# A change to a kernel

A Trainium2 kernel in Tile for eight cores. Each change is traced through the code before it is run; then its result is given, and at the end why.

## The reference

~~~python
import jax, jax.numpy as jnp
from jax import lax
import numpy as np
D_MODEL = 2048
BATCH = 1
SEQ = 256
DEPTH = 1
GDN_HEADS = 16
GDN_HEAD_K = 128
GDN_HEAD_V = 128
GDN_CONV = 4
GDN_CHUNK = 64
QK_W = GDN_HEADS * GDN_HEAD_K
V_W = GDN_HEADS * GDN_HEAD_V
SC_WIDTH = 2048
SC_CONV = 3
D_FF = -(-8 * D_MODEL // (3 * 256)) * 256
EPS = 1e-6
IN_SIZES = (QK_W, QK_W, V_W, V_W, GDN_HEADS, GDN_HEADS, SC_WIDTH, SC_WIDTH, SC_WIDTH, D_MODEL, D_MODEL)
IN_WIDTH = sum(IN_SIZES)
kernel_name = "hybrid_gdn_shortconv_gated_merge"
def rms_norm(x, g):
    xf = x.astype(jnp.float32)
    y = xf * lax.rsqrt(jnp.mean(xf * xf, axis=-1, keepdims=True) + EPS)
    return (y * g.astype(jnp.float32)).astype(x.dtype)
def l2_norm(x):
    return x * lax.rsqrt(jnp.sum(x * x, axis=-1, keepdims=True) + EPS)
def partition(t, sizes):
    out, start = [], 0
    for s in sizes:
        out.append(t[..., start:start + s])
        start += s
    return out
def causal_dwconv(x, w):
    K = w.shape[0]
    T = x.shape[1]
    xp = jnp.pad(x, ((0, 0), (K - 1, 0), (0, 0)))
    y = xp[:, 0:T] * w[0]
    for i in range(1, K):
        y = y + xp[:, i:i + T] * w[i]
    return y
def gated_delta_chunked(q, k, v, g, beta):
    Bn, T, H, Dk = q.shape
    Dv = v.shape[-1]
    C = GDN_CHUNK
    N = T // C
    def to_chunks(t):
        t = jnp.moveaxis(t, 2, 1)
        return t.reshape(t.shape[:2] + (N, C) + t.shape[3:])
    q, k, v, g, beta = map(to_chunks, (q * (Dk ** -0.5), k, v, g, beta))
    g = jnp.cumsum(g, axis=-1)
    causal = jnp.tril(jnp.ones((C, C), dtype=bool))
    strict = jnp.tril(jnp.ones((C, C), dtype=bool), -1)
    decay = jnp.exp(jnp.where(causal, g[..., :, None] - g[..., None, :], -jnp.inf))
    k_beta = k * beta[..., None]
    a_low = jnp.where(strict, jnp.einsum('bhnid,bhnjd->bhnij', k_beta, k) * decay, 0.0)
    t_mat = a_low + jnp.eye(C, dtype=a_low.dtype)
    rhs = jnp.concatenate([v * beta[..., None], k_beta * jnp.exp(g)[..., None]], axis=-1)
    sol = lax.linalg.triangular_solve(t_mat, rhs, left_side=True, lower=True, unit_diagonal=True)
    u, w = sol[..., :Dv], sol[..., Dv:]
    attn_intra = jnp.einsum('bhnid,bhnjd->bhnij', q, k) * decay
    q_dec = q * jnp.exp(g)[..., None]
    g_last = g[..., -1]
    k_dec = k * jnp.exp(g_last[..., None] - g)[..., None]
    def step(S, xs):
        q_c, k_c, u_c, w_c, attn_c, gl_c = xs
        v_new = u_c - jnp.einsum('bhcd,bhdv->bhcv', w_c, S)
        o = jnp.einsum('bhcd,bhdv->bhcv', q_c, S) + jnp.einsum('bhij,bhjv->bhiv', attn_c, v_new)
        S = S * jnp.exp(gl_c)[..., None, None] + jnp.einsum('bhcd,bhcv->bhdv', k_c, v_new)
        return S, o
    xs = tuple(jnp.moveaxis(t, 2, 0) for t in (q_dec, k_dec, u, w, attn_intra, g_last))
    S0 = jnp.zeros((Bn, H, Dk, Dv), dtype=jnp.float32)
    _, o = lax.scan(step, S0, xs)
    o = jnp.moveaxis(o, 0, 2).reshape(Bn, H, T, Dv)
    return jnp.moveaxis(o, 1, 2)
def gdn_branch(q, k, v, z, b, a, conv_w, A_log, dt_bias, norm_g):
    Bn, T, _ = q.shape
    dtype = q.dtype
    qkv = jax.nn.silu(causal_dwconv(jnp.concatenate([q, k, v], axis=-1), conv_w))
    q, k, v = partition(qkv.astype(jnp.float32), (QK_W, QK_W, V_W))
    q = l2_norm(q.reshape(Bn, T, GDN_HEADS, GDN_HEAD_K))
    k = l2_norm(k.reshape(Bn, T, GDN_HEADS, GDN_HEAD_K))
    v = v.reshape(Bn, T, GDN_HEADS, GDN_HEAD_V)
    beta = jax.nn.sigmoid(b.astype(jnp.float32))
    g = -jnp.exp(A_log.astype(jnp.float32)) * jax.nn.softplus(a.astype(jnp.float32) + dt_bias.astype(jnp.float32))
    o = gated_delta_chunked(q, k, v, g, beta)
    o = rms_norm(o, norm_g) * jax.nn.silu(z.reshape(Bn, T, GDN_HEADS, GDN_HEAD_V).astype(jnp.float32))
    return o.reshape(Bn, T, V_W).astype(dtype)
def setup_float32(seed: int = 0) -> dict:
    key = jax.random.key(0)
    ks = jax.random.split(key, 17)
    L = DEPTH
    nrm = lambda k, shape, fan_in: jax.random.normal(k, shape, jnp.float32) * (fan_in ** -0.5)
    gain = lambda k, shape: 1.0 + 0.02 * jax.random.normal(k, shape, jnp.float32)
    return {
        "x": jax.random.normal(ks[0], (BATCH, SEQ, D_MODEL), jnp.float32),
        "ln_mix_g": gain(ks[1], (L, D_MODEL)),
        "w_in": nrm(ks[2], (L, D_MODEL, IN_WIDTH), D_MODEL),
        "conv_qkv_w": nrm(ks[3], (L, GDN_CONV, 2 * QK_W + V_W), GDN_CONV),
        "A_log": jnp.log(jax.random.uniform(ks[4], (L, GDN_HEADS), jnp.float32, 1.0, 16.0)),
        "dt_bias": 0.1 * jax.random.normal(ks[5], (L, GDN_HEADS), jnp.float32),
        "gdn_norm_g": gain(ks[6], (L, GDN_HEAD_V)),
        "w_proj_a": nrm(ks[7], (L, V_W, D_MODEL), V_W),
        "conv_sc_w": nrm(ks[8], (L, SC_CONV, SC_WIDTH), SC_CONV),
        "w_proj_b": nrm(ks[9], (L, SC_WIDTH, D_MODEL), SC_WIDTH),
        "w_out": nrm(ks[10], (L, D_MODEL, D_MODEL), D_MODEL),
        "ln_ffn_g": gain(ks[11], (L, D_MODEL)),
        "w_gate": nrm(ks[12], (L, D_MODEL, D_FF), D_MODEL),
        "w_up": nrm(ks[13], (L, D_MODEL, D_FF), D_MODEL),
        "w_down": nrm(ks[14], (L, D_FF, D_MODEL), D_FF),
        "ln_final_g": gain(ks[15], (D_MODEL,)),
    }
def reference_float32(x, ln_mix_g, w_in, conv_qkv_w, A_log, dt_bias, gdn_norm_g, w_proj_a, conv_sc_w,
              w_proj_b, w_out, ln_ffn_g, w_gate, w_up, w_down, ln_final_g):
    h = x
    for l in range(DEPTH):
        xn = rms_norm(h, ln_mix_g[l])
        proj = jnp.einsum('btd,de->bte', xn, w_in[l])
        q, k, v, z, b, a, sc_b, sc_c, sc_h, gate_a, gate_b = partition(proj, IN_SIZES)
        o_a = gdn_branch(q, k, v, z, b, a, conv_qkv_w[l], A_log[l], dt_bias[l], gdn_norm_g[l])
        o_b = sc_b * causal_dwconv(sc_c * sc_h, conv_sc_w[l])
        merged = (jax.nn.sigmoid(gate_a) * jnp.einsum('btv,vd->btd', o_a, w_proj_a[l])
                  + jax.nn.sigmoid(gate_b) * jnp.einsum('btc,cd->btd', o_b, w_proj_b[l]))
        h = h + jnp.einsum('btd,de->bte', merged, w_out[l])
        hn = rms_norm(h, ln_ffn_g[l])
        ff = jax.nn.silu(jnp.einsum('btd,df->btf', hn, w_gate[l])) * jnp.einsum('btd,df->btf', hn, w_up[l])
        h = h + jnp.einsum('btf,fd->btd', ff, w_down[l])
    return rms_norm(h, ln_final_g)
_drawn_inputs = setup_float32
def setup_float32(seed=0):
    import zlib
    import numpy as np
    out = dict(_drawn_inputs(seed))
    spreads = {}
    factors = {'dt_bias': 8.0, 'gdn_norm_g': 8.0, 'ln_ffn_g': 4.446, 'ln_final_g': 2.748}
    for name, (base, spread) in spreads.items():
        noise = np.random.default_rng([zlib.crc32(name.encode()), seed]).standard_normal(out[name].shape)
        drawn = base * np.exp(spread * noise) if base else spread * noise
        out[name] = __import__('jax').numpy.asarray(drawn.astype(out[name].dtype))
    for name, factor in factors.items():
        out[name] = (out[name] * factor).astype(out[name].dtype)
    return out
def setup_inputs():
    return {k: jnp.asarray(v).astype(jnp.bfloat16) for k, v in setup_float32(0).items()}
def reference(**inputs):
    out = reference_float32(**{k: v.astype(jnp.float32) for k, v in inputs.items()})
    return jax.tree.map(lambda v: v.astype(jnp.bfloat16), out)
~~~

## The kernel

This version passes the check below.

~~~python
import numpy as np
import ml_dtypes
import concourse.bass as bass
from concourse import mybir
AX = ("core_a", "core_b", "hbm")
BF = mybir.dt.bfloat16
F32 = mybir.dt.float32
AF = mybir.ActivationFunctionType
OP = mybir.AluOpType
AXX = mybir.AxisListType.X
D = 2048
KT = 16
EPS = 1e-6
GROUPS = [list(range(8))]
def input_shard_spec():
    col = (None, None, AX)
    return {
        "w_proj_a": col,
        "w_proj_b": col,
        "w_out": col,
        "w_gate": col,
        "w_up": col,
        "w_down": col,
        "conv_sc_w": col,
        "A_log": (None, AX),
        "dt_bias": (None, AX),
        "ln_ffn_g": (None, AX),
        "ln_final_g": (AX,),
    }
def _consts():
    i = np.arange(128)
    cols = []
    cols.append(np.eye(128))
    cols.append(np.ones((128, 128)))
    cols.append((i[:, None] <= i[None, :]) * 1.0)
    cols.append(np.where(i[:, None] <= i[None, :], 0.0, -1e30))
    low = lambda m: -1.0 * (
        (i[:, None] // (2 * m) == i[None, :] // (2 * m))
        & ((i[:, None] // m) % 2 == 1)
        & ((i[None, :] // m) % 2 == 0)
    )
    cols.append(low(1).T)
    for m in (2, 4, 8, 16, 32, 64):
        cols.append(low(m))
    return np.concatenate(cols, axis=1).astype(ml_dtypes.bfloat16)
def kernel(tc, ins, outs):
    nc = tc.nc
    out = outs[0]
    V, A, G, PE, SP = nc.vector, nc.scalar, nc.gpsimd, nc.tensor, nc.sync
    x = ins["x"][0]
    w_in = ins["w_in"][0]
    wa, wb, wo = ins["w_proj_a"][0], ins["w_proj_b"][0], ins["w_out"][0]
    wg, wu, wd = ins["w_gate"][0], ins["w_up"][0], ins["w_down"][0]
    cdram = nc.inline_tensor(_consts(), name="gdn_consts")
    import contextlib
    es = contextlib.ExitStack()
    with es, nc.allow_non_contiguous_dma(reason="small parameter loads"), nc.allow_low_precision(reason="bf16 operands"):
        per = es.enter_context(tc.sbuf_pool(name="per", bufs=1))
        wpool = es.enter_context(tc.sbuf_pool(name="w8", bufs=6))
        def P(shape, dt, name):
            return per.tile(shape, dt, name=name)
        wgu = P([128, KT, 1408], BF, "wgu")
        ex = [P([128, 8, 2, 128], BF, f"ex{i}") for i in range(6)]
        ob_all, oa_all, mg_all = ex[0:2], ex[2:4], ex[4:6]
        h_all = [P([128, 8, 256], BF, f"h_all{h}") for h in range(2)]
        s_all = [P([128, 8, 2], BF, f"s_all{h}") for h in range(4)]
        cst = P([128, 11, 128], BF, "cst")
        ident, ones, utri, negm, nm1T = (cst[:, k, :] for k in range(5))
        nmask = {m: cst[:, 5 + k, :] for k, m in enumerate((2, 4, 8, 16, 32, 64))}
        xT_own = P([128, 2, 256], BF, "xT_own")
        vec = P([128, 49], F32, "vec")
        gmix, cw, csc, ng, gffn = vec[:, 0:16], vec[:, 16:40], vec[:, 40:46], vec[:, 46:47], vec[:, 47:49]
        gfin = P([128, 256], BF, "gfin")
        hT = [P([128, 2, 128], F32, f"hT{h}") for h in range(2)]
        htok = [P([128, 256], F32, f"htok{h}") for h in range(2)]
        tga = P([128, 2, 256], F32, "tga")
        tgb = P([128, 2, 256], F32, "tgb")
        hpay = [P([128, 256], BF, f"hpay{h}") for h in range(2)]
        mpay = [P([128, 2, 128], BF, f"mpay{h}") for h in range(2)]
        rbc = [P([128, 128], F32, f"rbc{h}") for h in range(2)]
        mhalf = P([128, 4], F32, "mhalf")
        phalf = P([128, 2, 2], F32, "phalf")
        V.memset(mhalf[:], -0.5)
        V.memset(phalf[:], 0.5)
        stA = es.enter_context(contextlib.ExitStack())
        ccA = stA.enter_context(tc.collective(
            replica_groups=GROUPS,
            shared_outs=[t[:] for t in (*ex, *h_all, *s_all)],
            sems=20))
        semA = iter(ccA.sems)
        def rsqrt(dst, src, eps, scale=1.0):
            V.tensor_scalar(dst, src, scale, eps, OP.mult, OP.add)
            return G.tensor_tensor(dst, dst, mhalf[:, 0:dst.shape[1]], op=OP.pow)
        def dep(later, earlier, cls):
            tc.add_manual_dep(later.ins, earlier.ins.name,
                              mybir.DependencyInfo(cls, mybir.DependencyReason.DATA), reason="kernel order")
        def after(later, earlier):
            dep(later, earlier, mybir.DependencyClass.NoSync)
        stream = []
        def wdma(dst, src, ahead=5):
            i = SP.dma_start(out=dst, in_=src)
            if len(stream) >= ahead:
                dep(i, stream[-ahead], mybir.DependencyClass.Sync)
            stream.append(i)
            return i
        def hilo(dst, src):
            V.tensor_scalar(dst[:, 0:1], src, EPS / 8, None, OP.add)
            return V.scalar_tensor_tensor(dst[:, 1:2], src, EPS / 8, dst[:, 0:1], OP.add, OP.subtract)
        def rms(dst, src):
            V.reduce_sum(dst[:], src[:], axis=mybir.AxisListType.XY)
            G.tensor_tensor(dst[:], dst[:], mhalf[:, 0:1], op=OP.pow)
        def allgather(cc, sem, dst, src, pat):
            inc = cc.remote_dma_broadcast_einops(dst, src, remote_sem=sem, repeat=pat)
            cc.wait_inc(sem, inc, acquire=[dst])
        with contextlib.ExitStack() as early:
            ep = early.enter_context(tc.sbuf_pool(name="early", bufs=1))
            def E(shape, dt, name):
                return ep.tile(shape, dt, name=name)
            def T2(shape, name):
                return ep.tile(shape, F32, name=name, tag="f2", bufs=4)
            def T1(shape, name):
                return ep.tile(shape, BF, name=name, tag="b1", bufs=3)
            xt = wpool.tile([128, 2, D], BF, name="xt", tag="w8")
            xnT = E([128, KT, 256], BF, "xnT")
            wab = E([128, KT, 32], BF, "wab")
            warm = T1([128, 512], "warm")
            V.memset(warm[:], 0.0)
            def load_x(c):
                SP.dma_start(out=xt[:, :, c * 512:(c + 1) * 512],
                             in_=x[:, c * 512:(c + 1) * 512].rearrange("(a p) f -> p a f", p=128))
            load_x(0)
            load_x(1)
            vrowA = E([16, 128], BF, "vrowA")
            vrowB = E([9, 128], BF, "vrowB")
            cvr = E([4, 3, 256], BF, "cvr")
            alog = E([128, 2], BF, "alog")
            dtb = E([128, 2], BF, "dtb")
            cv3 = cdram[:, :].rearrange("p (k c) -> p k c", c=128)
            A.dma_start(out=cst[:, 0:2, :], in_=cv3[:, 0:2, :])
            A.dma_start(out=vrowA[:], in_=ins["ln_mix_g"][0].rearrange("(k p) -> k p", p=128))
            pid = nc.partition_id()
            G.dma_start(out=cvr[:], in_=ins["conv_qkv_w"][0].rearrange("t (s e) -> t s e", s=3)[:, :, bass.ds(pid * 256, 256)])
            G.dma_start(out=alog[:], in_=ins["A_log"][0].partition_broadcast(128))
            G.dma_start(out=dtb[:], in_=ins["dt_bias"][0].partition_broadcast(128))
            G.dma_start(out=vrowB[0:6, :], in_=ins["conv_sc_w"][0].rearrange("t (h c) -> (t h) c", h=2))
            G.dma_start(out=vrowB[6:7, :], in_=ins["gdn_norm_g"][:, :])
            G.dma_start(out=vrowB[7:9, :], in_=ins["ln_ffn_g"][0].rearrange("(h c) -> h c", h=2))
            G.dma_start(out=gfin[:], in_=ins["ln_final_g"][:].partition_broadcast(128))
            xo = E([128, 2, 256], BF, "xo")
            def load_sq(src, name):
                t = wpool.tile([128, KT, 256], BF, name=name, tag="w8")
                for qd in range(4):
                    wdma(t[:, qd * 4:(qd + 1) * 4, :], src[qd * 512:(qd + 1) * 512, :].rearrange("(k p) c -> p k c", p=128))
                return t
            def load_in(off, name):
                return load_sq(w_in[:, bass.ds(pid * 256 + off, 256)], name)
            w_k = wpool.tile([128, KT, 256], BF, name="w_k", tag="w8")
            for qd in range(4):
                wdma(w_k[:, qd * 4:(qd + 1) * 4, :], w_in[qd * 512:(qd + 1) * 512, bass.ds(pid * 256 + 2048, 256)].rearrange("(k p) c -> p k c", p=128))
                if qd < 2:
                    load_x(qd + 2)
            wdma(wab[:], w_in[:, 8192:8224].rearrange("(k p) c -> p k c", p=128))
            w_v = load_in(4096, "w_v")
            wdma(cst[:, 2:, :], cv3[:, 2:, :])
            w_q = load_in(0, "w_q")
            w_z = load_in(6144, "w_z")
            wdma(xo[:], x[:, bass.ds(pid * 256, 256)].rearrange("(a p) f -> p a f", p=128))
            w_ga = load_in(14368, "w_ga")
            w_c = load_in(8224 + 2048, "w_c")
            w_h = load_in(8224 + 4096, "w_h")
            w_b = load_in(8224, "w_b")
            w_gb = load_in(14368 + 2048, "w_gb")
            w_pa = load_sq(wa, "w_pa")
            w_pb = load_sq(wb, "w_pb")
            w_o = load_sq(wo, "w_o")
            GOFF = (0, 512, 1024)
            for blk, wdt in ((0, 256), (1, 256), (2, 192)):
                for gu, src in ((0, wg), (1, wu)):
                    o = GOFF[blk] + gu * wdt
                    for qd in range(4):
                        wdma(wgu[:, qd * 4:(qd + 1) * 4, o:o + wdt],
                             src[qd * 512:(qd + 1) * 512, blk * 256:blk * 256 + wdt].rearrange("(k p) c -> p k c", p=128),
                             2)
            ps1 = early.enter_context(tc.psum_pool(name="psA", bufs=1))
            def proj_ps(name):
                return ps1.tile([128, 2, 256], F32, name=name, tag="proj", bufs=3)
            def big_ps(name, shape=(128, 4, 128), dt=F32):
                return ps1.tile(list(shape), dt, name=name, tag="big", bufs=3)
            def inv_ps(name, a, shape):
                return ps1.tile(list(shape), F32, name=name, tag=f"inv{a}", bufs=1)
            tsl = lambda a: slice(a * 128, (a + 1) * 128)
            A.preload_act_table_set("natural_log_exp_and_others")
            wps = proj_ps("wps")
            for i in range(6):
                PE.matmul(wps[:].rearrange("p a t -> p (a t)"), warm[:, 0:128], warm[:], start=True, stop=True)
            gps0 = big_ps("gps0", (128, 16), BF)
            PE.transpose(gps0[:], vrowA[:], ident[0:16, 0:16])
            V.tensor_copy(gmix, gps0[:])
            for c in range(4):
                tp = big_ps("tpx", (128, 4, 256), BF)
                for k in range(4):
                    for a in range(2):
                        PE.transpose(tp[:, k, tsl(a)], xt[:, a, (c * 4 + k) * 128:(c * 4 + k + 1) * 128], ident)
                if c % 2 == 0:
                    V.tensor_tensor(xnT[:, c * 4:c * 4 + 4, :], tp[:], gmix[:, c * 4:c * 4 + 4].unsqueeze(2).to_broadcast([128, 4, 256]), OP.mult)
                else:
                    for k in range(4):
                        A.activation(xnT[:, c * 4 + k, :], tp[:, k, :], AF.Copy, scale=gmix[:, c * 4 + k:c * 4 + k + 1])
            ss = E([128, 2, 4], F32, "ss")
            rs = E([128, 2], F32, "rs")
            junkA = T1([128, 512], "junkA")
            junkV = T1([128, 512], "junkV")
            for c in range(4):
                sl = slice(c * 512, (c + 1) * 512)
                V.scalar_tensor_tensor(junkV[:], xt[:, 0, sl], 1.0, xt[:, 0, sl], OP.mult, OP.mult, accum_out=ss[:, 0, c:c + 1])
                A.activation(junkA[:], xt[:, 1, sl], AF.Square, accum_out=ss[:, 1, c:c + 1])
            V.reduce_sum(rs[:], ss[:], axis=AXX)
            pw = rsqrt(rs[:], rs[:], EPS, 1.0 / D)
            rb = E([128, 256], F32, "rb")
            rb2 = E([128, 256], F32, "rb2")
            def row_broadcast(dst, src, n):
                dgf = T2([128, n, 128], "dgf")
                dg = T1([128, 2, n, 128], "dg")
                for i in range(n):
                    V.tensor_scalar(dgf[:, i, :], ident, src[:, i:i + 1], None, OP.mult)
                V.tensor_copy(dg[:, 0], dgf[:])
                V.tensor_tensor(dg[:, 1], dgf[:], dg[:, 0], OP.subtract)
                rp = big_ps("rp", (128, n * 128))
                for i in range(2):
                    PE.matmul(rp[:], ones, dg[:, i].rearrange("p n t -> p (n t)"), start=(i == 0), stop=(i == 1))
                A.activation(dst, rp[:], AF.Copy)
            row_broadcast(rb[:], rs, 2)
            A.activation(rb2[:], rb[:], AF.Square)
            rbb = rb[:].unsqueeze(1).to_broadcast([128, 2, 256])
            def proj(w, name):
                ps = proj_ps(name)
                for ct in range(2):
                    for k in range(KT):
                        PE.matmul(ps[:, ct, :], w[:, k, ct * 128:(ct + 1) * 128], xnT[:, k, :], start=(k == 0), stop=(k == KT - 1))
                return ps
            kps = [proj_ps(f"kps{ct}") for ct in range(2)]
            for k in range(KT):
                for ct in range(2):
                    PE.matmul(kps[ct][:, 0, :], w_k[:, k, ct * 128:(ct + 1) * 128], xnT[:, k, :], start=(k == 0), stop=(k == KT - 1))
            kps = [t[:, 0, :] for t in kps]
            abps = big_ps("abps", (128, 2, 32))
            for a in range(2):
                for k in range(KT):
                    PE.matmul(abps[:, a, :], xnT[:, k, tsl(a)], wab[:, k, :], start=(k == 0), stop=(k == KT - 1))
            ab = E([128, 2, 2, 2], F32, "ab")
            abv = abps[:].rearrange("p a (j e) -> p a j e", j=2)[:, :, :, bass.ds(pid * 2, 2)]
            for a in range(2):
                V.tensor_scalar(ab[:, a], abv[:, a], rs[:, a:a + 1], None, OP.mult)
            b_, a_ = ab[:, :, 0, :], ab[:, :, 1, :]
            pst = big_ps("pst", (128, 40), BF)
            for s in range(3):
                for h in range(2):
                    i = s * 2 + h
                    PE.transpose(pst[:, i * 4:i * 4 + 4], cvr[:, s, h * 128:(h + 1) * 128], ident[0:4, 0:4])
            PE.transpose(pst[:, 24:33], vrowB[:], ident[0:9, 0:9])
            V.tensor_copy(vec[:, 16:49], pst[:, 0:33])
            beta = E([128, 2, 2], F32, "beta")
            e0 = A.activation(beta[:], b_, AF.Exp, scale=-1.0)
            nega = E([128, 2], F32, "nega")
            after(A.activation(nega[:], alog[:], AF.Exp), e0)
            V.tensor_scalar(nega[:], nega[:], -1.0, None, OP.mult)
            V.tensor_scalar(beta[:], beta[:], 1.0, None, OP.add)
            V.reciprocal(beta[:], beta[:])
            y = E([128, 2, 2], F32, "y")
            V.tensor_tensor(y[:], a_, dtb[:].unsqueeze(1).to_broadcast([128, 2, 2]), OP.add)
            sp = E([128, 2, 2], F32, "sp")
            A.activation(sp[:], y[:], AF.Abs)
            A.activation(sp[:], sp[:], AF.Exp, scale=-1.0)
            A.activation(sp[:], sp[:], AF.Ln, bias=1.0)
            V.scalar_tensor_tensor(sp[:], y[:], 0.0, sp[:], OP.max, OP.add)
            gg = E([128, 2, 2], F32, "gg")
            V.tensor_tensor(gg[:], sp[:], nega[:].unsqueeze(1).to_broadcast([128, 2, 2]), OP.mult)
            ghi = E([128, 2, 2], BF, "ghi")
            glo = E([128, 2, 2], BF, "glo")
            V.tensor_copy(ghi[:], gg[:])
            V.tensor_tensor(glo[:], gg[:], ghi[:], OP.subtract)
            gbc = ep.tile([128, 2, 4, 128], BF, name="gbc", tag="f2", bufs=4)
            G.tensor_copy(gbc[:, 0], ghi[:].rearrange("p a h -> p (a h)").unsqueeze(2).to_broadcast([128, 4, 128]))
            G.tensor_copy(gbc[:, 1], glo[:].rearrange("p a h -> p (a h)").unsqueeze(2).to_broadcast([128, 4, 128]))
            gps = big_ps("gps", (128, 3, 2))
            for a in range(2):
                PE.matmul(gps[:, a, :], utri, ghi[:, a, :], start=True, stop=False)
                PE.matmul(gps[:, a, :], utri, glo[:, a, :], start=False, stop=True)
            PE.matmul(gps[:, 2, :], ones, ghi[:, 0, :], start=True, stop=False)
            PE.matmul(gps[:, 2, :], ones, glo[:, 0, :], start=False, stop=True)
            Gc = E([128, 3, 2], F32, "Gc")
            V.tensor_copy(Gc[:], gps[:])
            grow = big_ps("grow")
            for u in range(4):
                PE.matmul(grow[:, u, :], gbc[:, 0, u, :], utri, start=True, stop=False)
                PE.matmul(grow[:, u, :], gbc[:, 1, u, :], utri, start=False, stop=True)
            DT = E([128, 4, 128], F32, "DT")
            for u in range(4):
                V.scalar_tensor_tensor(DT[:, u, :], grow[:, u, :], Gc[:, u // 2, u % 2:u % 2 + 1], negm, OP.subtract, OP.add)
            e1 = A.activation(DT[:], DT[:], AF.Exp)
            eGrow = E([128, 2, 128], F32, "eGrow")
            e2 = A.activation(eGrow[:], grow[:, 2:4, :], AF.Exp)
            neG = E([128, 2], F32, "neG")
            e3 = A.activation(neG[:], Gc[:, 1, :], AF.Exp)
            V.tensor_scalar(neG[:], neG[:], -1.0, None, OP.mult)
            kd = E([128, 2], F32, "kd")
            V.tensor_tensor(kd[:], Gc[:, 2, :], Gc[:, 0, :], OP.subtract)
            e4 = A.activation(kd[:], kd[:], AF.Exp)
            tbl = A.preload_act_table_set("silu_and_others")
            for e in (e1, e2, e3, e4):
                after(tbl, e)
            def evac_pre(ps, name):
                pre = ep.tile([128, 2, 259], BF, name=name + "_pre", tag="pre", bufs=3)
                G.memset(pre[:, :, 0:3], 0.0)
                for h in range(2):
                    V.tensor_tensor(pre[:, h, 3:], ps[h], rb[:], OP.mult)
                return pre
            def conv_silu(pre, s, name):
                acc = T2([128, 2, 256], name + "_acc")
                r = E([128, 2, 256], BF, name)
                for h in range(2):
                    c0 = (s * 2 + h) * 4
                    V.tensor_scalar(acc[:, h, :], pre[:, h, 0:256], cw[:, c0:c0 + 1], None, OP.mult)
                    for t in range(1, 4):
                        V.scalar_tensor_tensor(acc[:, h, :], pre[:, h, t:t + 256], cw[:, c0 + t:c0 + t + 1], acc[:, h, :], OP.mult, OP.add)
                    after(A.activation(r[:, h, :], acc[:, h, :], AF.Silu), tbl)
                return r
            kpre = evac_pre(kps, "k")
            kT = conv_silu(kpre, 1, "kT")
            ksq = T1([128, 2, 256], "ksq")
            for h in range(2):
                A.activation(ksq[:, h, :], kT[:, h, :], AF.Square)
            KK = big_ps("KK")
            for h in range(2):
                for a in range(2):
                    PE.matmul(KK[:, a * 2 + h, :], kT[:, h, tsl(a)], kT[:, h, tsl(a)], start=True, stop=True)
            kss = big_ps("kss", (128, 2, 2))
            for u in range(4):
                a, h = u // 2, u % 2
                PE.matmul(kss[:, a, h:h + 1], ksq[:, h, tsl(a)], ones[:, 0:1], start=True, stop=True)
            nk2 = E([128, 2, 2], F32, "nk2")
            V.tensor_scalar(nk2[:], kss[:], EPS, None, OP.add)
            snk = E([128, 2, 2], F32, "snk")
            G.tensor_tensor(snk[:], nk2[:], phalf[:], op=OP.pow)
            c1 = E([128, 2, 2], F32, "c1")
            V.reciprocal(c1[:], nk2[:])
            V.tensor_tensor(c1[:], c1[:], beta[:], OP.mult)
            AT = E([128, 4, 128], BF, "AT")
            XX = [E([128, 2, 2, 128], BF, f"XX{a}") for a in range(2)]
            levels = (2, 4, 8, 16, 32, 64)
            Zn = {(m, a): E([128, 2, 128], BF, f"Zn{m}_{a}") for m in levels for a in range(2)}
            for m in levels:
                for a in range(2):
                    after(G.memset(Zn[m, a][:], 0.0), pw)
            def bc2(m):
                return m.unsqueeze(1).to_broadcast([128, 2, 128])
            for a in range(2):
                for h in range(2):
                    u = a * 2 + h
                    V.scalar_tensor_tensor(AT[:, u, :], KK[:, u, :], c1[:, a, h:h + 1], DT[:, u, :], OP.mult, OP.mult)
                t1 = T1([128, 2, 128], f"t1_{a}")
                V.tensor_tensor(t1[:], AT[:, 2 * a:2 * a + 2, :], bc2(nm1T), OP.mult)
                V.tensor_tensor(XX[a][:, 1], t1[:], bc2(ident), OP.add)
                xp = inv_ps("xp0", a, (128, 2, 128))
                for h in range(2):
                    PE.matmul(xp[:, h, :], XX[a][:, 1, h, :], ident, start=True, stop=True)
                A.activation(XX[a][:, 0], xp[:], AF.Copy)
            def par(ap, m, odd):
                return ap.rearrange("p (b two m) -> p b two m", two=2, m=m)[:, :, odd, :]
            def par2(ap, m, odd):
                return ap.rearrange("p h (b two m) -> p h b two m", two=2, m=m)[:, :, :, odd, :]
            def cmp2(ap, m):
                return ap.rearrange("p h (b m) -> p h b m", m=m)
            for m in levels:
                for a in range(2):
                    zp = inv_ps("zp", a, (128, 2, 64))
                    for h in range(2):
                        PE.matmul(zp[:, h, :], AT[:, 2 * a + h, :], par(XX[a][:, 0, h, :], m, 0), start=True, stop=True)
                    mk = par(nmask[m], m, 0).unsqueeze(1).to_broadcast([128, 2, 64 // m, m])
                    V.tensor_tensor(par2(Zn[m, a][:], m, 0), cmp2(zp[:], m), mk, OP.mult)
                    xp = inv_ps("xp", a, (128, 2, 2, 64))
                    if m < 64:
                        for h in range(2):
                            PE.matmul(xp[:, 0, h, :], XX[a][:, 1, h, :], par(Zn[m, a][:, h, :], m, 0), start=True, stop=True)
                    for h in range(2):
                        PE.matmul(xp[:, 1, h, :], Zn[m, a][:, h, :], par(XX[a][:, 1, h, :], m, 1), start=True, stop=True)
                    for w in ((0, 1) if m < 64 else (1,)):
                        dst = par2(XX[a][:, w], m, w)
                        V.tensor_tensor(dst, dst, cmp2(xp[:, w], m), OP.add)
            vps2 = proj(w_v, "vps2")
            vT = conv_silu(evac_pre([vps2[:, h, :] for h in range(2)], "v"), 2, "vT")
            vtp = big_ps("vtp", (128, 8, 128), BF)
            for h in range(2):
                for a in range(2):
                    PE.transpose(vtp[:, 4 + a * 2 + h, :], kT[:, h, tsl(a)], ident)
            for h in range(2):
                for a in range(2):
                    PE.transpose(vtp[:, a * 2 + h, :], vT[:, h, tsl(a)], ident)
            vtok = E([128, 4, 128], BF, "vtok")
            kdec = E([128, 2, 128], BF, "kdec")
            kneg = E([128, 2, 128], BF, "kneg")
            for h in range(2):
                A.activation(kneg[:, h, :], vtp[:, 6 + h, :], AF.Copy, scale=neG[:, h:h + 1])
                A.activation(kdec[:, h, :], vtp[:, 4 + h, :], AF.Copy, scale=kd[:, h:h + 1])
            for u in range(4):
                A.activation(vtok[:, u, :], vtp[:, u, :], AF.Copy, scale=snk[:, u // 2, u % 2:u % 2 + 1])
            qps = proj(w_q, "qps")
            qT = conv_silu(evac_pre([qps[:, h, :] for h in range(2)], "q"), 0, "qT")
            qsq = E([128, 2, 256], BF, "qsq")
            A.activation(qsq[:], qT[:], AF.Square, scale=float(np.sqrt(EPS * 128 * 128)))
            yp = inv_ps("yp", 0, (128, 2, 128))
            u0 = E([128, 2, 128], BF, "u0")
            u1 = E([128, 2, 128], BF, "u1")
            for h in range(2):
                PE.matmul(yp[:, h, :], XX[0][:, 1, h, :], vtok[:, h, :], start=True, stop=True)
            for h in range(2):
                V.tensor_scalar(u0[:, h, :], yp[:, h, :], c1[:, 0, h:h + 1], None, OP.mult)
            wps1 = inv_ps("wps1", 1, (128, 2, 128))
            for h in range(2):
                PE.matmul(wps1[:, h, :], kneg[:, h, :], XX[1][:, 1, h, :], start=True, stop=True)
            wT = E([128, 2, 128], BF, "wT")
            A.activation(wT[:], wps1[:], AF.Copy)
            sps = inv_ps("sps", 0, (128, 2, 128))
            for h in range(2):
                PE.matmul(sps[:, h, :], kdec[:, h, :], u0[:, h, :], start=True, stop=True)
            S = E([128, 2, 128], BF, "S")
            A.activation(S[:], sps[:], AF.Copy)
            yp1 = inv_ps("yp1", 1, (128, 2, 128))
            for h in range(2):
                PE.matmul(yp1[:, h, :], XX[1][:, 1, h, :], vtok[:, 2 + h, :], start=True, stop=False)
                PE.matmul(yp1[:, h, :], wT[:, h, :], S[:, h, :], start=False, stop=True)
            for h in range(2):
                V.tensor_scalar(u1[:, h, :], yp1[:, h, :], c1[:, 1, h:h + 1], None, OP.mult)
            KQ = big_ps("KQ")
            for u in range(4):
                a, h = u // 2, u % 2
                PE.matmul(KQ[:, u, :], kT[:, h, tsl(a)], qT[:, h, tsl(a)], start=True, stop=True)
            atT = E([128, 4, 128], BF, "atT")
            V.tensor_tensor(atT[:], KQ[:], DT[:], OP.mult)
            qdT = E([128, 2, 128], BF, "qdT")
            V.tensor_tensor(qdT[:], qT[:, :, 128:256], eGrow[:], OP.mult)
            zps = proj(w_z, "zps")
            zs = T2([128, 2, 256], "zs")
            A.activation(zs[:], zps[:], AF.Copy)
            G.tensor_tensor(zs[:], zs[:], rbb, op=OP.mult)
            after(A.activation(zs[:], zs[:], AF.Silu), tbl)
            V.tensor_scalar(zs[:], zs[:], ng, float(np.sqrt(128.0)), OP.mult, OP.mult)
            gaps = proj(w_ga, "gaps")
            A.activation(tga[:], gaps[:], AF.Copy)
            G.tensor_tensor(tga[:], tga[:], rbb, op=OP.mult)
            after(A.activation(tga[:], tga[:], AF.Tanh, scale=0.5), tbl)
            oa = [E([128, 2, 128], BF, f"oa{a}") for a in range(2)]
            for a in range(2):
                oT = inv_ps(f"oT{a}", a, (128, 2, 128))
                for h in range(2):
                    if a == 0:
                        PE.matmul(oT[:, h, :], u0[:, h, :], atT[:, h, :], start=True, stop=True)
                    else:
                        PE.matmul(oT[:, h, :], S[:, h, :], qdT[:, h, :], start=True, stop=False)
                        PE.matmul(oT[:, h, :], u1[:, h, :], atT[:, 2 + h, :], start=False, stop=True)
                osq = T1([128, 2, 128], f"osq{a}")
                A.activation(osq[:], oT[:], AF.Square)
                oss = big_ps("oss", (128, 2))
                for h in range(2):
                    PE.matmul(oss[:, h:h + 1], qsq[:, h, tsl(a)], ones[:, 0:1], start=True, stop=False)
                    PE.matmul(oss[:, h:h + 1], osq[:, h, :], ones[:, 0:1], start=False, stop=True)
                ro = E([128, 2], F32, f"ro{a}")
                rsqrt(ro[:], oss[:], EPS * 128 * 128 * EPS)
                dro = T1([128, 2, 128], f"dro{a}")
                for h in range(2):
                    V.tensor_scalar(dro[:, h, :], ident, ro[:, h:h + 1], None, OP.mult)
                oz = T2([128, 2, 128], f"oz{a}")
                V.tensor_tensor(oz[:], oT[:], zs[:, :, tsl(a)], OP.mult)
                rop = inv_ps("rop", a, (128, 256))
                PE.matmul(rop[:], ones, dro[:].rearrange("p h t -> p (h t)"), start=True, stop=True)
                V.tensor_tensor(oa[a][:], rop[:].rearrange("p (h t) -> p h t", h=2), oz[:], OP.mult)
                allgather(ccA, next(semA), oa_all[a][:], oa[a][:], "R p j t -> S p R j t")
            cps = proj(w_c, "cps")
            c_sb = T2([128, 2, 256], "c_sb")
            A.activation(c_sb[:], cps[:], AF.Copy)
            G.tensor_tensor(c_sb[:], c_sb[:], rb2[:].unsqueeze(1).to_broadcast([128, 2, 256]), op=OP.mult)
            hps = proj(w_h, "hps")
            ypre = E([128, 2, 258], F32, "ypre")
            G.memset(ypre[:, :, 0:2], 0.0)
            V.tensor_tensor(ypre[:, :, 2:], hps[:], c_sb[:], OP.mult)
            yc = T2([128, 2, 256], "yc")
            for h in range(2):
                V.tensor_scalar(yc[:, h, :], ypre[:, h, 0:256], csc[:, h:h + 1], None, OP.mult)
                for t in range(1, 3):
                    V.scalar_tensor_tensor(yc[:, h, :], ypre[:, h, t:t + 256], csc[:, 2 * t + h:2 * t + h + 1], yc[:, h, :], OP.mult, OP.add)
            V.tensor_tensor(yc[:], yc[:], rbb, OP.mult)
            bps = proj(w_b, "bps")
            ob = [E([128, 2, 128], BF, f"ob{h}") for h in range(2)]
            for hf in range(2):
                V.tensor_tensor(ob[hf][:], bps[:, :, tsl(hf)], yc[:, :, tsl(hf)], OP.mult)
                allgather(ccA, next(semA), ob_all[hf][:], ob[hf][:], "R p j t -> S p R j t")
            gbps = proj(w_gb, "gbps")
            V.tensor_tensor(tgb[:], gbps[:], rbb, OP.mult)
            after(A.activation(tgb[:], tgb[:], AF.Tanh, scale=0.5), tbl)
            xop = big_ps("xop", (128, 2, 256), BF)
            for ct in range(2):
                for a in range(2):
                    PE.transpose(xop[:, ct, tsl(a)], xo[:, a, ct * 128:(ct + 1) * 128], ident)
            V.tensor_copy(xT_own[:], xop[:])
            def half(w, src, hf, name, evac):
                for ct in range(2):
                    ps = (proj_ps if ct else big_ps)(name)
                    ps = ps[:, 0, 0:128]
                    for k in range(KT):
                        PE.matmul(ps, w[:, k, ct * 128:(ct + 1) * 128], src[hf][:, k // 2, k % 2, :], start=(k == 0), stop=(k == KT - 1))
                    evac(ct, ps)
            for hf in range(2):
                m1 = T2([128, 2, 128], f"m1_{hf}")
                tb = T2([128, 2, 128], f"tb{hf}")
                def evac_a(ct, ps):
                    V.scalar_tensor_tensor(m1[:, ct], tga[:, ct, tsl(hf)], 1.0, ps, OP.add, OP.mult)
                def evac_b(ct, ps):
                    V.scalar_tensor_tensor(tb[:, ct], tgb[:, ct, tsl(hf)], 1.0, ps, OP.add, OP.mult)
                    V.tensor_tensor(mpay[hf][:, ct], m1[:, ct], tb[:, ct], OP.add)
                half(w_pa, oa_all, hf, "pa", evac_a)
                half(w_pb, ob_all, hf, "pb", evac_b)
                allgather(ccA, next(semA), mg_all[hf][:], mpay[hf][:], "R p j t -> S p R j t")
            for hf in range(2):
                hsq = T1([128, 2, 128], f"hsq{hf}")
                def evac_h(ct, ps):
                    V.scalar_tensor_tensor(hT[hf][:, ct], ps, 0.5, xT_own[:, ct, tsl(hf)], OP.mult, OP.add)
                    V.tensor_scalar(hpay[hf][:, ct * 128:(ct + 1) * 128], hT[hf][:, ct], gffn[:, ct:ct + 1], None, OP.mult)
                    A.activation(hsq[:, ct], hT[hf][:, ct], AF.Square, scale=float(D) ** -0.5)
                half(w_o, mg_all, hf, "ho", evac_h)
                allgather(ccA, next(semA), h_all[hf][:], hpay[hf][:], "R p f -> S p R f")
                hs = big_ps("hs", (128, 1))
                for ct in range(2):
                    PE.matmul(hs[:], hsq[:, ct, :], ones[:, 0:1], start=(ct == 0), stop=(ct == 1))
                hss = E([128, 2], BF, f"hss{hf}")
                hilo(hss[:], hs[:])
                allgather(ccA, next(semA), s_all[hf][:], hss[:], "R p f -> S p R f")
            wds = []
            wdr = wd.rearrange("(r x) c -> r x c", r=8)
            for q in range(3):
                t = wpool.tile([128, 2, 8, 256], BF, name=f"wd{q}", tag="w8")
                for j in range(2):
                    ct = 2 * q + j
                    n = 128 if ct < 5 else 64
                    for r in range(2):
                        wdma(t[0:n, j, 4 * r:4 * r + 4, :], wdr[4 * r:4 * r + 4, ct * 128:ct * 128 + n, :].rearrange("r p c -> p r c"), 3)
                wds.append(t)
            ff = [ex[0:3], ex[3:6]]
            pay = [[E([128, 2, 128], BF, f"fp{h}{c}") for c in range(3)] for h in range(2)]
            for h in range(2):
                G.memset(pay[h][2][64:128, 1, :], 0.0)
            def gate_up(hf, pr):
                hx = h_all[hf]
                rhs = lambda k: hx[:, k // 2, (k % 2) * 128:(k % 2) * 128 + 128]
                gp = ps1.tile([128, 4, 128], F32, name="gp", tag="proj", bufs=3)
                for i in range(4 if pr < 2 else 3):
                    c0 = GOFF[pr] + i * 128
                    for k in range(KT):
                        PE.matmul(gp[:, i, :], wgu[:, k, c0:c0 + 128], rhs(k), start=(k == 0), stop=(k == KT - 1))
                if pr == 0:
                    s8 = E([128, 1], F32, f"s8_{hf}")
                    rms(s8, s_all[hf])
                    row_broadcast(rbc[hf][:], s8, 1)
                r = rbc[hf][:]
                tg = T2([128, 2, 128], "tg")
                tu = T2([128, 2, 128], "tu")
                sg = T2([128, 2, 128], "sg")
                py = pay[hf][pr]
                r2 = r.unsqueeze(1).to_broadcast([128, 2, 128])
                lo, hi = slice(0, 64), slice(64, 128)
                if pr < 2:
                    V.tensor_tensor(tg[:], gp[:, 0:2], r2, OP.mult)
                    A.activation(sg[:], tg[:], AF.Silu)
                    V.tensor_tensor(tu[:], gp[:, 2:4], r2, OP.mult)
                    V.tensor_tensor(py[:], sg[:], tu[:], OP.mult)
                else:
                    V.tensor_tensor(tg[:, 0], gp[:, 0], r, OP.mult)
                    V.tensor_tensor(tg[lo, 1], gp[lo, 1], r[lo], OP.mult)
                    A.activation(sg[:, 0], tg[:, 0], AF.Silu)
                    A.activation(sg[lo, 1], tg[lo, 1], AF.Silu)
                    V.tensor_tensor(tu[lo, 0], gp[hi, 1], r[hi], OP.mult)
                    V.tensor_tensor(tu[hi, 0], gp[lo, 2], r[lo], OP.mult)
                    V.tensor_tensor(tu[lo, 1], gp[hi, 2], r[hi], OP.mult)
                    V.tensor_tensor(py[:, 0], sg[:, 0], tu[:, 0], OP.mult)
                    V.tensor_tensor(py[lo, 1], sg[lo, 1], tu[lo, 1], OP.mult)
                allgather(ccA, next(semA), ff[hf][pr][:], py[:], "R p j t -> S p R j t")
            fence, fin_ops = [], []
            def down(hf):
                dp = big_ps("dp", (128, 256))
                n = 0
                for ct in range(6):
                    kk = slice(0, 64) if ct == 5 else slice(0, 128)
                    for r in range(8):
                        i = PE.matmul(dp[:], ff[hf][ct // 2][kk, r, ct % 2, :], wds[ct // 2][kk, ct % 2, r, :], start=(n == 0), stop=(n == 47))
                        if n == 0 and fence:
                            after(i, fence[0])
                        n += 1
                fence[:] = [i]
                return dp
            for pr in range(3):
                for hf in range(2):
                    gate_up(hf, pr)
                if pr == 0:
                    identf = E([128, 128], F32, "identf")
                    V.tensor_copy(identf[:], ident)
                    for hf in range(2):
                        hp = big_ps("hp", (128, 256))
                        for ct in range(2):
                            PE.transpose(hp[:, ct * 128:(ct + 1) * 128], hT[hf][:, ct, :], identf[:])
                        V.tensor_copy(htok[hf][:], hp[:])
            opay = [E([128, 256], BF, f"opay{h}") for h in range(2)]
            for hf in range(2):
                dp = down(hf)
                h2 = T2([128, 256], f"h2_{hf}")
                i = V.tensor_tensor(h2[:], dp[:], htok[hf][:], OP.add)
                for f in fin_ops:
                    after(i, f)
                hj = T1([128, 256], f"hj{hf}")
                os_ = E([128, 1], F32, f"os{hf}")
                oss_ = E([128, 2], BF, f"oss{hf}")
                A.activation(hj[:], h2[:], AF.Square, scale=float(D) ** -0.5, accum_out=os_[:])
                hilo(oss_[:], os_[:])
                V.tensor_tensor(opay[hf][:], h2[:], gfin[:], OP.mult)
                oall, sall = h_all[hf], s_all[2 + hf]
                allgather(ccA, next(semA), sall[:], oss_[:], "R p f -> S p R f")
                allgather(ccA, next(semA), oall[:], opay[hf][:], "R p f -> S p R f")
                so = E([128, 1], F32, f"so{hf}")
                rms(so, sall)
                fin = wpool.tile([128, 8, 256], BF, name=f"fin{hf}", tag="w8")
                rows = slice(hf * 128, (hf + 1) * 128)
                of = out[0, rows, :].rearrange("p (r c) -> p r c", r=8)
                oa_v = oall[:].rearrange("p r c -> p (r c)")
                fv = fin[:].rearrange("p r c -> p (r c)")
                fin_ops = []
                for lo, hi in ((0, 640), (640, 1280)):
                    fin_ops.append(V.tensor_scalar(fv[:, lo:hi], oa_v[:, lo:hi], so[:], None, OP.mult))
                    SP.dma_start(out=out[0, rows, lo:hi], in_=fv[:, lo:hi])
                for lo, hi in ((1280, 1664), (1664, 2048)):
                    A.activation(fv[:, lo:hi], oa_v[:, lo:hi], AF.Copy, scale=so[:])
                    A.dma_start(out=out[0, rows, lo:hi], in_=fv[:, lo:hi])
~~~

## The check

Each version is built for the chip and then run in the instruction-level simulator with its race detector on. The run must end, and the outputs must be finite and agree with the reference within bounds. A version can fail by a data race, a semaphore race, a deadlock, NaN or inf, wrong values, a read of memory that it has not written, or a refusal by the build. The simulator fills memory that was never written with NaN and refuses most reads of bytes that still belong to an earlier tile. Tile gives a tile its slot at its first write; tiles of one tag take their slots in the order in which the code first writes them, while other ready work may be reordered; a deadlock over slots is found when the kernel is built. The race detector takes semaphore waits and drains, with what follows from them, as order. Queue order serves between TensorE's matmuls and transposes, except in the row-tile case below; on another engine it does not order a compute instruction's write after an earlier compute instruction's read, whatever the distance. It also counts as data races, when nothing orders them, two engines on one PSUM bank and 32-partition quadrant, reads included; two matmuls from different row tiles of one tiling mode into one bank and quadrant; and two Pool instructions in which different Q7 cores both read or both write the same 16 partitions, the cores being counted from each operand's start partition. A wait on an engine's compute instruction covers its earlier compute instructions. Most reads of SBUF or PSUM bytes last written under another tensor's name are refused, padding included.

## Change 1, to the kernel above

~~~diff
--- before.py
+++ after.py
@@ -173,14 +173,10 @@
             w_pa = load_sq(wa, "w_pa")
             w_pb = load_sq(wb, "w_pb")
             w_o = load_sq(wo, "w_o")
-            GOFF = (0, 512, 1024)
-            for blk, wdt in ((0, 256), (1, 256), (2, 192)):
-                for gu, src in ((0, wg), (1, wu)):
-                    o = GOFF[blk] + gu * wdt
-                    for qd in range(4):
-                        wdma(wgu[:, qd * 4:(qd + 1) * 4, o:o + wdt],
-                             src[qd * 512:(qd + 1) * 512, blk * 256:blk * 256 + wdt].rearrange("(k p) c -> p k c", p=128),
-                             2)
+            for o, src, c0, wdt, kp in ((0, wg, 256, 448, 2), (448, wu, 256, 448, 2), (896, wg, 0, 256, 4), (1152, wu, 0, 256, 4)):
+                for k in range(0, KT, kp):
+                    wdma(wgu[:, k:k + kp, o:o + wdt],
+                         src[k * 128:(k + kp) * 128, c0:c0 + wdt].rearrange("(k p) c -> p k c", p=128), 3)
             ps1 = early.enter_context(tc.psum_pool(name="psA", bufs=1))
             def proj_ps(name):
                 return ps1.tile([128, 2, 256], F32, name=name, tag="proj", bufs=3)
@@ -534,60 +530,71 @@
                 hss = E([128, 2], BF, f"hss{hf}")
                 hilo(hss[:], hs[:])
                 allgather(ccA, next(semA), s_all[hf][:], hss[:], "R p f -> S p R f")
-            wds = []
             wdr = wd.rearrange("(r x) c -> r x c", r=8)
-            for q in range(3):
+            wds = [None] * 3
+            for q in (1, 2, 0):
                 t = wpool.tile([128, 2, 8, 256], BF, name=f"wd{q}", tag="w8")
                 for j in range(2):
                     ct = 2 * q + j
                     n = 128 if ct < 5 else 64
                     for r in range(2):
                         wdma(t[0:n, j, 4 * r:4 * r + 4, :], wdr[4 * r:4 * r + 4, ct * 128:ct * 128 + n, :].rearrange("r p c -> p r c"), 3)
-                wds.append(t)
+                wds[q] = t
             ff = [ex[0:3], ex[3:6]]
             pay = [[E([128, 2, 128], BF, f"fp{h}{c}") for c in range(3)] for h in range(2)]
             for h in range(2):
                 G.memset(pay[h][2][64:128, 1, :], 0.0)
+            lo, hi = slice(0, 64), slice(64, 128)
+            tgs = [[E([128, 2, 128], F32, f"tg2_{h}") for h in range(2)], [E([128, 2, 128], F32, f"tu2_{h}") for h in range(2)]]
             def gate_up(hf, pr):
                 hx = h_all[hf]
-                rhs = lambda k: hx[:, k // 2, (k % 2) * 128:(k % 2) * 128 + 128]
+                py = pay[hf][pr]
+                def mm(ps, c0):
+                    for k in range(KT):
+                        PE.matmul(ps, wgu[:, k, c0:c0 + 128], hx[:, k // 2, (k % 2) * 128:(k % 2) * 128 + 128], start=(k == 0), stop=(k == KT - 1))
+                if pr == 1:
+                    gt = big_ps("gt", (128, 128))
+                    mm(gt[:], 384)
                 gp = ps1.tile([128, 4, 128], F32, name="gp", tag="proj", bufs=3)
-                for i in range(4 if pr < 2 else 3):
-                    c0 = GOFF[pr] + i * 128
-                    for k in range(KT):
-                        PE.matmul(gp[:, i, :], wgu[:, k, c0:c0 + 128], rhs(k), start=(k == 0), stop=(k == KT - 1))
-                if pr == 0:
+                for i, c0 in enumerate(((896, 1024, 1152, 1280), (0, 128, 512, 640), (256, 768))[pr]):
+                    mm(gp[:, i, :], c0)
+                if pr == 1:
                     s8 = E([128, 1], F32, f"s8_{hf}")
                     rms(s8, s_all[hf])
                     row_broadcast(rbc[hf][:], s8, 1)
                 r = rbc[hf][:]
-                tg = T2([128, 2, 128], "tg")
-                tu = T2([128, 2, 128], "tu")
+                r2 = r.unsqueeze(1).to_broadcast([128, 2, 128])
                 sg = T2([128, 2, 128], "sg")
-                py = pay[hf][pr]
-                r2 = r.unsqueeze(1).to_broadcast([128, 2, 128])
-                lo, hi = slice(0, 64), slice(64, 128)
+                tg2, tu2 = tgs[0][hf], tgs[1][hf]
                 if pr < 2:
+                    tg = T2([128, 2, 128], "tg")
+                    tu = T2([128, 2, 128], "tu")
                     V.tensor_tensor(tg[:], gp[:, 0:2], r2, OP.mult)
                     A.activation(sg[:], tg[:], AF.Silu)
-                    V.tensor_tensor(tu[:], gp[:, 2:4], r2, OP.mult)
+                    if pr == 0:
+                        V.tensor_tensor(tu[:], gp[:, 2:4], r2, OP.mult)
+                    else:
+                        V.tensor_tensor(tu[lo, 0], gt[hi], r[hi], OP.mult)
+                        V.tensor_tensor(tu[hi, 0], gp[lo, 2], r[lo], OP.mult)
+                        V.tensor_tensor(tu[lo, 1], gp[hi, 2], r[hi], OP.mult)
+                        V.tensor_tensor(tu[hi, 1], gp[lo, 3], r[lo], OP.mult)
+                        V.tensor_tensor(tg2[lo, 1], gt[lo], r[lo], OP.mult)
+                        V.tensor_tensor(tu2[lo, 0], gp[hi, 3], r[hi], OP.mult)
                     V.tensor_tensor(py[:], sg[:], tu[:], OP.mult)
                 else:
-                    V.tensor_tensor(tg[:, 0], gp[:, 0], r, OP.mult)
-                    V.tensor_tensor(tg[lo, 1], gp[lo, 1], r[lo], OP.mult)
-                    A.activation(sg[:, 0], tg[:, 0], AF.Silu)
-                    A.activation(sg[lo, 1], tg[lo, 1], AF.Silu)
-                    V.tensor_tensor(tu[lo, 0], gp[hi, 1], r[hi], OP.mult)
-                    V.tensor_tensor(tu[hi, 0], gp[lo, 2], r[lo], OP.mult)
-                    V.tensor_tensor(tu[lo, 1], gp[hi, 2], r[hi], OP.mult)
-                    V.tensor_tensor(py[:, 0], sg[:, 0], tu[:, 0], OP.mult)
-                    V.tensor_tensor(py[lo, 1], sg[lo, 1], tu[lo, 1], OP.mult)
+                    V.tensor_tensor(tg2[:, 0], gp[:, 0], r, OP.mult)
+                    A.activation(sg[:, 0], tg2[:, 0], AF.Silu)
+                    A.activation(sg[lo, 1], tg2[lo, 1], AF.Silu)
+                    V.tensor_tensor(tu2[hi, 0], gp[lo, 1], r[lo], OP.mult)
+                    V.tensor_tensor(tu2[lo, 1], gp[hi, 1], r[hi], OP.mult)
+                    V.tensor_tensor(py[:, 0], sg[:, 0], tu2[:, 0], OP.mult)
+                    V.tensor_tensor(py[lo, 1], sg[lo, 1], tu2[lo, 1], OP.mult)
                 allgather(ccA, next(semA), ff[hf][pr][:], py[:], "R p j t -> S p R j t")
             fence, fin_ops = [], []
             def down(hf):
                 dp = big_ps("dp", (128, 256))
                 n = 0
-                for ct in range(6):
+                for ct in (2, 3, 4, 5, 0, 1):
                     kk = slice(0, 64) if ct == 5 else slice(0, 128)
                     for r in range(8):
                         i = PE.matmul(dp[:], ff[hf][ct // 2][kk, r, ct % 2, :], wds[ct // 2][kk, ct % 2, r, :], start=(n == 0), stop=(n == 47))
@@ -596,10 +603,10 @@
                         n += 1
                 fence[:] = [i]
                 return dp
-            for pr in range(3):
+            for pr in (1, 2, 0):
                 for hf in range(2):
                     gate_up(hf, pr)
-                if pr == 0:
+                if pr == 1:
                     identf = E([128, 128], F32, "identf")
                     V.tensor_copy(identf[:], ident)
                     for hf in range(2):
~~~

### Trace

Step 1, the hunks.
- Hunk 1: the `wgu` loads get a new column layout (gate 256..703 at 0, up 256..703 at 448, gate 0..255 at 896, up 0..255 at 1152), 24 DMAs in `stream`, lookahead 3 instead of 2. `GOFF` goes.
- Hunk 2: the `wd` tiles (tag `w8`) are loaded in the order 1, 2, 0. `tgs` adds four SBUF tiles. `lo, hi` move outward. `gate_up` gets new column lists, a PSUM tile `gt` (tag `big`), and `rbc` computed at `pr == 1`. `down` runs `ct` in the order 2,3,4,5,0,1.
- Hunk 3: `pr` runs 1, 2, 0, so the gathers into `ex` come in another order.

Step 2, `wgu` coverage. D_FF is 22*256 = 5632, so each core has 704 columns. First entry: `o`=0, `c0`=256, `wdt`=448, `kp`=2, so k = 0, 2, ..., 14, rows k*128 to (k+2)*128, source columns 256..703. Second: destination 448..895. Third and fourth: `kp`=4, destinations 896..1151 and 1152..1407, source 0..255. The 1408 columns are filled once each, and no source passes 704. The DMA count is 8+8+4+4 = 24. The tile is persistent, so no slot is awaited, and each Sync dependency points three DMAs back. No cycle arises here.

Step 3, do the matmul columns match the evacuation?
- `pr`=1: `gp` 0 and 1 hold gate 256..383 and 384..511. `gp` 2 at 512 holds up 320..447; `gp` 3 at 640 holds up 448..575. `gt` at 384 holds gate 640..703 in its low half and up 256..319 in its high half.
- `tu[lo, 0]` = `gt[hi]` is up 256..319, `tu[hi, 0]` = `gp[lo, 2]` is 320..383, `tu[lo, 1]` = `gp[hi, 2]` is 384..447, `tu[hi, 1]` = `gp[lo, 3]` is 448..511. This pairs with gate 256..511.
- Set aside: `tg2[lo, 1]` = gate 640..703, `tu2[lo, 0]` = `gp[hi, 3]` = up 512..575.
- `pr`=2: `gp` 0 at 256 is gate 512..639; `gp` 1 at 768 is up 576..703. `tu2[hi, 0]` takes 576..639 and `tu2[lo, 1]` takes 640..703. Both products pair equal columns.
- `pr`=0: 896, 1024 are gate 0..255 and 1152, 1280 are up 0..255.
Every number agrees.

Step 4, is any unwritten byte read? `py[:, 0]` reads `tu2[:, 0]`, low half written at `pr`=1, high half at `pr`=2. `tg2[:, 0]` is written at `pr`=2. `tg2[lo, 1]` and `tu2[lo, 1]` are read only in `lo`, and `sg[lo, 1]` likewise. Upper rows of `pay[h][2][.., 1]` come from the memset. `rbc[hf]` is written at `pr == 1`, which runs first. The names `tg2_0`, `tu2_0` and so on persist across the two calls. The later `for lo, hi in ((0, 640), ...)` rebinds the closure's names, but all `gate_up` calls precede it. Nothing unwritten is reached.

Step 5, operand rules. The new multiplies have one PSUM input and one SBUF input, both at the same start partition (0 or 64), and output to SBUF. The PSUM page limits a Vector instruction to one tensor input in PSUM, which is met; the two-SBUF-input products start at partition 0 together. `gt` is [128,128] F32 in one bank, and `gp` uses 2 KiB at most, one bank. Groups inside `gp` run one after another, each finished before the next `start`, so clearing the bank's bits harms no open group.

Step 6, slots. `big` has three. First writes run gt0, rp0, gt1, rp1, then the `hp` tiles. rp1 can take rp0's slot, and gt0's readers need only `rbc[0]`, that is rp0. No ring forms. `gp` in `proj` is evacuated after `rbc`, whose matmul needs no `proj` slot. In `f2`, one call writes dgf, tg, sg, tu: four slots, each released by forward work; `pr`=2 uses only sg. The `w8` sequence still has 18 tiles with only the `wd` names permuted, and the `wds` index follows q.

Step 7, space. Growth is 4*1024 = 4096 bytes per partition. `per`: 45056 + 24576 + 8192 + 128 + 2816 + 1024 + 224 + 512 + 4096 + 4096 + 3072 + 64 = 93856. `w8`: 6*8192 = 49152. `early`, with tags f2 8192, b1 3072, pre 3168 and 46048 of named tiles: 60480. Total 203488, new total 207584, against about 208 KiB. About 5 KiB remain, so it fits.

Step 8, `down`. The first matmul is `ct`=2, r=0 with K=128 and `start`; the last is `ct`=1, r=7, n=47 with `stop`. `ct`=5 (K=64) now lies in the middle. K=64 beside K=128 is not two row tiles of one tiling mode, and TensorE's queue order serves. `ct`//2 indexes `ff` and `wds` alike, and 2, 3, 4, 5, 0, 1 covers all six. The sum merely changes order.

Step 9, remote writes over live buffers. `ff[0][1]` is ex1, which was `ob_all[1]`, and it is now the first gather. A peer sends it after receiving `h_all[0]` and `s_all[0]` from this core, hence after this core's `w_o` matmuls of half 0. By data alone those need only `mg_all[0]`, not `half(w_pb, ob_all, 1, ...)`. Can this core still be reading ex1? The `w_pb` half 1 matmuls precede in code, their inputs arrive earlier, and their `proj` tile is first written before the `proj` tile of `w_o` half 0, which `hpay[0]` also needs. The remaining k steps of that `w_pb` tile are ready at higher code priority than a group awaiting a gather. Matmuls complete in program order by the TensorE page, and a wait on a TensorE instruction covers earlier ones, so the Vector evacuation behind `hpay[0]` follows the ex1 reads.

Step 10, the other buffers. ex4 (`mg_all[0]`) is written after `h_all[1]`, from `w_o` half 1, behind half 0 on TensorE. ex2 (`oa_all[0]`) was read by `w_pa` half 0. ex5 (`mg_all[1]`) is written after `h_all[1]`, which needs its readers' results. ex0 and ex3 come last. The final overwrite of `h_all[hf]` needs `down(hf)` on the peer, hence this core's `ff[hf][0]`, sent after the last read of `h_all[hf]`. Gathers still number 2+2+2+4+6+4 = 20, matching `sems=20`, in one code order on every core.

Step 11, weighing. No fault was found. The riskiest access is the early remote write into ex1 while `ob_all[1]` was lately in use; it is closed by TensorE order between `half(w_pb, ob_all, hf, ...)` and `half(w_o, mg_all, hf, ...)`, together with the wait behind `hpay[0]`. That order leans on the schedule, so a small risk of a data race stays. The forecast is a pass.

Verdict before the run: it passes the check (chance of passing: 83 in 100).

### Result

The version passed the check.

## Why change 1 passed

A near version gave wrong values:

~~~text
AssertionError: relative error 4.182379e-01 > 2e-2
assert 0.41823792705696083 < 0.02
~~~

From that version to this one:

~~~diff
--- before.py
+++ after.py
@@ -178,5 +178,4 @@
                     wdma(wgu[:, k:k + kp, o:o + wdt],
                          src[k * 128:(k + kp) * 128, c0:c0 + wdt].rearrange("(k p) c -> p k c", p=128), 3)
-            GCOL = ((896, 1024, 1152, 1280), (0, 128, 448, 576), (256, 384, 768))
             ps1 = early.enter_context(tc.psum_pool(name="psA", bufs=1))
             def proj_ps(name):
@@ -546,11 +545,18 @@
             for h in range(2):
                 G.memset(pay[h][2][64:128, 1, :], 0.0)
+            lo, hi = slice(0, 64), slice(64, 128)
+            tgs = [[E([128, 2, 128], F32, f"tg2_{h}") for h in range(2)], [E([128, 2, 128], F32, f"tu2_{h}") for h in range(2)]]
             def gate_up(hf, pr):
                 hx = h_all[hf]
-                rhs = lambda k: hx[:, k // 2, (k % 2) * 128:(k % 2) * 128 + 128]
+                py = pay[hf][pr]
+                def mm(ps, c0):
+                    for k in range(KT):
+                        PE.matmul(ps, wgu[:, k, c0:c0 + 128], hx[:, k // 2, (k % 2) * 128:(k % 2) * 128 + 128], start=(k == 0), stop=(k == KT - 1))
+                if pr == 1:
+                    gt = big_ps("gt", (128, 128))
+                    mm(gt[:], 384)
                 gp = ps1.tile([128, 4, 128], F32, name="gp", tag="proj", bufs=3)
-                for i, c0 in enumerate(GCOL[pr]):
-                    for k in range(KT):
-                        PE.matmul(gp[:, i, :], wgu[:, k, c0:c0 + 128], rhs(k), start=(k == 0), stop=(k == KT - 1))
+                for i, c0 in enumerate(((896, 1024, 1152, 1280), (0, 128, 512, 640), (256, 768))[pr]):
+                    mm(gp[:, i, :], c0)
                 if pr == 1:
                     s8 = E([128, 1], F32, f"s8_{hf}")
@@ -558,25 +564,30 @@
                     row_broadcast(rbc[hf][:], s8, 1)
                 r = rbc[hf][:]
-                tg = T2([128, 2, 128], "tg")
-                tu = T2([128, 2, 128], "tu")
+                r2 = r.unsqueeze(1).to_broadcast([128, 2, 128])
                 sg = T2([128, 2, 128], "sg")
-                py = pay[hf][pr]
-                r2 = r.unsqueeze(1).to_broadcast([128, 2, 128])
-                lo, hi = slice(0, 64), slice(64, 128)
+                tg2, tu2 = tgs[0][hf], tgs[1][hf]
                 if pr < 2:
+                    tg = T2([128, 2, 128], "tg")
+                    tu = T2([128, 2, 128], "tu")
                     V.tensor_tensor(tg[:], gp[:, 0:2], r2, OP.mult)
                     A.activation(sg[:], tg[:], AF.Silu)
-                    V.tensor_tensor(tu[:], gp[:, 2:4], r2, OP.mult)
+                    if pr == 0:
+                        V.tensor_tensor(tu[:], gp[:, 2:4], r2, OP.mult)
+                    else:
+                        V.tensor_tensor(tu[lo, 0], gt[hi], r[hi], OP.mult)
+                        V.tensor_tensor(tu[hi, 0], gp[lo, 2], r[lo], OP.mult)
+                        V.tensor_tensor(tu[lo, 1], gp[hi, 2], r[hi], OP.mult)
+                        V.tensor_tensor(tu[hi, 1], gp[lo, 3], r[lo], OP.mult)
+                        V.tensor_tensor(tg2[lo, 1], gt[lo], r[lo], OP.mult)
+                        V.tensor_tensor(tu2[lo, 0], gp[hi, 3], r[hi], OP.mult)
                     V.tensor_tensor(py[:], sg[:], tu[:], OP.mult)
                 else:
-                    V.tensor_tensor(tg[:, 0], gp[:, 0], r, OP.mult)
-                    V.tensor_tensor(tg[lo, 1], gp[lo, 1], r[lo], OP.mult)
-                    A.activation(sg[:, 0], tg[:, 0], AF.Silu)
-                    A.activation(sg[lo, 1], tg[lo, 1], AF.Silu)
-                    V.tensor_tensor(tu[lo, 0], gp[hi, 1], r[hi], OP.mult)
-                    V.tensor_tensor(tu[hi, 0], gp[lo, 2], r[lo], OP.mult)
-                    V.tensor_tensor(tu[lo, 1], gp[hi, 2], r[hi], OP.mult)
-                    V.tensor_tensor(py[:, 0], sg[:, 0], tu[:, 0], OP.mult)
-                    V.tensor_tensor(py[lo, 1], sg[lo, 1], tu[lo, 1], OP.mult)
+                    V.tensor_tensor(tg2[:, 0], gp[:, 0], r, OP.mult)
+                    A.activation(sg[:, 0], tg2[:, 0], AF.Silu)
+                    A.activation(sg[lo, 1], tg2[lo, 1], AF.Silu)
+                    V.tensor_tensor(tu2[hi, 0], gp[lo, 1], r[lo], OP.mult)
+                    V.tensor_tensor(tu2[lo, 1], gp[hi, 1], r[hi], OP.mult)
+                    V.tensor_tensor(py[:, 0], sg[:, 0], tu2[:, 0], OP.mult)
+                    V.tensor_tensor(py[lo, 1], sg[lo, 1], tu2[lo, 1], OP.mult)
                 allgather(ccA, next(semA), ff[hf][pr][:], py[:], "R p j t -> S p R j t")
             fence, fin_ops = [], []
~~~

The place most easily broken is the pairing of gate and up columns after the new `wgu` layout. Column 384 holds gate 640..703 in its low half and up 256..319 in its high half.

The near version used `GCOL` and read 256, 384, 768 at `pr` 2, keeping the passing kernel's `V.tensor_tensor(tu[lo, 0], gp[hi, 1], r[hi], OP.mult)`. That paired up 256..319 with gate 512..575. Up 512..575, at columns 704..767, was never read as a factor there. 64 of a core's 704 products were finite but wrong. The size fits: two independent factors on 64/704 give about sqrt(2/11), or 0.43, against the printed 0.418 (an estimate, not run).

In the passing kernel the third block sat at 1024 with width 192, so the high half of column group 1152 began at 1216, up 512: that layout protected the same line.

Here `pr` 1 reads 512 and 640 for up 320..575 and takes up 256..319 from `gt[hi]`. `V.tensor_tensor(tu2[lo, 0], gp[hi, 3], r[hi], OP.mult)` saves up 512..575 for `pr` 2, and `tg2[lo, 1]` saves gate 640..703.

The rule comes from the code: each product must join equal columns of `w_gate` and `w_up`.

The trace in hindsight. Step 3 decided it, by tracing all column lists to source columns; step 4 then closed the carried halves of `tg2` and `tu2`. Recounted: 24 loads and 1408 columns; 207584 bytes against about 208 KiB; 18 `w8` tiles; 48 matmuls in `down`; 20 gathers. Step 9 rests partly on a guess, the scheduler's "higher code priority", since tag order puts only the first writes of the `w_pb` half 1 tiles before those of `w_o` half 0. The clean simulator run settles that doubt for the schedule built, as it does the row-tile doubt of step 8; the slot and space doubts of steps 6 and 7 are settled by the build. A chip is not run.

To carry over. When a weight layout is repacked so that one 128-column group straddles two matrices, map each half of each matmul output back to its source columns and check that every elementwise product joins equal ones. Halves carried to a later call need their writer checked as well.
